# A change to a kernel

A Trainium2 kernel in Tile. Each change is traced through the code before it is run; then its result is given, and at the end why.

## The inputs

From the reference program:

~~~python
D_MODEL = 1024
BATCH = 1
SEQ = 1024
DEPTH = 2
NORM_EPS = 1e-5
N_EVEN = (DEPTH + 1) // 2
N_ODD = DEPTH // 2
POOL_WINDOWS = (2, 4, 8, 16)
N_POOL_GROUPS = len(POOL_WINDOWS)
POOL_WIDTH = D_MODEL
POOL_GC = POOL_WIDTH // N_POOL_GROUPS
CONV_WIDTH = D_MODEL
CONV_K = 3
EVEN_WIDTH = POOL_WIDTH + CONV_WIDTH
EVEN_IN = POOL_WIDTH + 3 * CONV_WIDTH + EVEN_WIDTH
HEAD_DIM = 64
N_HEADS = D_MODEL // HEAD_DIM
N_KV_HEADS = 2
GROUP = N_HEADS // N_KV_HEADS
ATTN_WIDTH = N_HEADS * HEAD_DIM
KV_WIDTH = N_KV_HEADS * HEAD_DIM
ODD_IN = ATTN_WIDTH + 2 * KV_WIDTH + ATTN_WIDTH
WINDOW = 128
Q_BLOCK = 128
ROPE_THETA = 500000.0
ROT_DIMS = HEAD_DIM // 4
kernel_name = "hybrid_pool_shortconv_swa_sink_trunk"
_first_inputs = setup_inputs
~~~

The reference program's inputs, by name, type and shape:

~~~text
x: float32 [1, 1024, 1024]
positions: int32 [1, 1024]
norm_g: float32 [2, 1024]
w_in_even: float32 [1, 1024, 6144]
w_pool: float32 [1, 4, 256, 256]
pool_scale: float32 [1, 1024]
conv_w: float32 [1, 3, 1024]
w_out_even: float32 [1, 2048, 1024]
w_in_odd: float32 [1, 1024, 2304]
b_in_odd: float32 [1, 2304]
attn_sinks: float32 [1, 16]
w_out_odd: float32 [1, 1024, 1024]
b_out_odd: float32 [1, 1024]
final_norm_g: float32 [1024]
~~~

## The kernel

This version passes the check below. Parts that the changes do not touch are left out, as marked.

~~~python
import contextlib
from fractions import Fraction
import concourse.bass as bass
import concourse.tile as tile
from concourse import mybir
from concourse.masks import make_identity
from concourse._compat import with_exitstack
F32 = mybir.dt.float32
F32R = mybir.dt.float32r
BF16 = mybir.dt.bfloat16
I32 = mybir.dt.int32
AF = mybir.ActivationFunctionType
ALU = mybir.AluOpType
AX = mybir.AxisListType
PSUM = bass.MemoryType.PSUM
P = 128
D = 1024
S = 1024
KT = D // P
NB = S // P
HALF = 512
WINDOWS = (2, 4, 8, 16)
HD = 64
NH = 16
EPS = 1e-5
NEG = -3.0e38
INV_FREQ = (1.0, 0.1939227432012558, 0.03760603070259094, 0.007292664609849453,
            0.0014142135623842478, 0.00027424818836152554, 5.3182957344688475e-05,
            1.0313385246263351e-05)
WARM = 8
W_BUFS = 9
T3_BUFS = 14
LEAD = 3
AHEAD = 6
AHEAD1 = 9
WO_FIRST = [(0, 0), (1, 0), (0, 1), (1, 1)]
WO_PLAN = {(1, 0, 0): [(0, 2)], (1, 0, 2): [(1, 2)], (1, 0, 4): [(0, 3)], (1, 0, 6): [(1, 3)]}
STEPS = (1, 3, 4, 6)
PI_DIGITS = "3.14159265358979323846264338327950288419716939937510582097494459230781640628620899"
C_G1, C_G2, C_PS, C_W0, C_W1, C_W2, C_BZ, C_BO, C_BQ = (8 * i for i in range(9))
NCOL = 72
def _turn_pieces(n, bits):
    rest = 1 / (2 * Fraction(PI_DIGITS))
    step = Fraction(1, 2) ** (bits + 2)
    out = []
    for _ in range(n):
        q = round(rest / step)
        out.append(float(q * step))
        rest -= q * step
        step /= 2 ** bits
    return out
def _sin_cos_coeffs():
    pi = Fraction(PI_DIGITS)
    s, c, fact = [], [], Fraction(1)
    for n in range(0, 16):
        if n:
            fact *= n
        t = pi ** n / fact * (-1) ** (n // 2)
        (s if n % 2 else c).append(float(t))
    return s[:7], c[:8]
@with_exitstack
def trunk(ctx, tc, x, xT, g1, pos, cols, w_in, w_pool, w_out, w_l1, b_kv, sinks, w_o, g_fin, out):
    nc = tc.nc
    mm, tr = nc.tensor.matmul, nc.tensor.transpose
    act = nc.scalar.activation
    tt, stt, ts = nc.vector.tensor_tensor, nc.vector.scalar_tensor_tensor, nc.vector.tensor_scalar
    ptt = nc.gpsimd.tensor_tensor
    const = ctx.enter_context(tc.tile_pool(name="const", bufs=1))
# ... lines 69 to 72 left out
    q_dram = tc.dram_tile([2, HD, NH, S], F32, name="q_dram")
    z_dram = tc.dram_tile([KT, P, S], F32, name="z_dram")
    pools = {}
    turn = [0]
    def psA(name=None):
        if "l1" in pools:
            return pools["ps"].tile([P, HALF], F32, name=pools["l1"], bufs=4)
        turn[0] += 1
        return pools["ps"].tile([P, HALF], F32, name=name or ("psA", "psD")[turn[0] % 2], bufs=2)
    def psB(dtype=F32):
        return pools["ps"].tile([P, HALF], dtype, name="psB", bufs=4)
    colt = const.tile([P, NCOL], F32, name="colt")
    ident = const.tile([P, P], F32, name="ident")
    make_identity(nc, ident)
    identr = const.tile([P, P], F32R, name="identr")
    nc.vector.tensor_copy(out=identr, in_=ident)
    ones = const.tile([P, P], F32, name="ones")
    nc.gpsimd.memset(ones, 1.0)
    onesr = const.tile([P, P], F32R, name="onesr")
    nc.vector.tensor_copy(out=onesr, in_=ones)
    warm = const.tile([P, 1], F32, name="warm")
    act(out=warm, in_=ones[:, 0:1], func=AF.Silu)
    umask = const.tile([P, 1, P], I32, name="umask")
# ... lines 96 to 98 left out
    cinv = const.tile([P, 16], F32, name="cinv")
    for i in range(16):
        nc.gpsimd.memset(cinv[:, i:i + 1], 1.0 / (i + 1))
    rcol0 = const.tile([P, NB], F32, name="rcol0")
    rcol1 = const.tile([P, NB], F32, name="rcol1")
    def col(base, i):
        return colt[:, base + i:base + i + 1]
    def rsqrt_mean(pool, out_ap, sums, n, part=None):
        v = pool.tile([P, 8], F32, name="rs_v", bufs=2)[:, :n]
        y = pool.tile([P, 8], F32, name="rs_y", bufs=2)[:, :n]
        a = pool.tile([P, 8], F32, name="rs_a", bufs=2)[:, :n]
        if n == 1:
            h = pool.tile([P, 1], F32, name="rs_h", bufs=2)
            for dst, c in ((v, 1.0), (h, -0.5)):
                ts(out=dst, in0=sums, scalar1=part, scalar2=c / D, op0=ALU.add, op1=ALU.mult)
        else:
            ts(out=v, in0=sums, scalar1=1.0 / D, scalar2=EPS, op0=ALU.mult, op1=ALU.add)
        ts(out=y.bitcast(I32), in0=v.bitcast(I32), scalar1=-0.5, scalar2=float(0x5F3759DF),
           op0=ALU.mult, op1=ALU.add)
        for it in range(3):
            z = out_ap if it == 2 else y
            if n == 1:
                ts(out=a, in0=y, scalar1=y, scalar2=h, op0=ALU.mult, op1=ALU.mult)
                ts(out=z, in0=a, scalar1=1.5, scalar2=y, op0=ALU.add, op1=ALU.mult)
            else:
                tt(out=a, in0=y, in1=y, op=ALU.mult)
                stt(out=a, in0=a, scalar=-0.5, in1=v, op0=ALU.mult, op1=ALU.mult)
                stt(out=z, in0=a, scalar=1.5, in1=y, op0=ALU.add, op1=ALU.mult)
    def diag_r(rcol, s):
        r = rcol[:, 4 * s:4 * s + 4]
        rh = const.tile([P, 4], F32R, name="rh", bufs=2)
        rl = const.tile([P, 4], F32, name="rl", bufs=2)
        nc.vector.tensor_copy(out=rh, in_=r)
        tt(out=rl, in0=r, in1=rh.bitcast(F32), op=ALU.subtract)
        dg = wp.tile([P, 2, 4, P], F32R, name="W")
        for i, v in enumerate((rh.bitcast(F32), rl)):
            tt(out=dg[:, i], in0=ident.unsqueeze(1).to_broadcast([P, 4, P]),
               in1=v.unsqueeze(2).to_broadcast([P, 4, P]), op=ALU.mult)
        return dg
    def spread_r(dg, bank):
        for i in range(2):
            mm(bank, lhsT=onesr, rhs=dg[:, i], start=(i == 0), stop=(i == 1))
        return bank
    def col_sums(acc):
        bank = psB()
        for b in range(4):
            mm(bank[:, 2 * b:2 * b + 2], lhsT=acc[:, b * P:(b + 1) * P], rhs=ones[:, 0:2],
               start=True, stop=True)
        return bank[:, 0:8].rearrange("p (b x) -> p b x", x=2)[:, :, 0]
    def split(dst_h, dst_l, src, sub=tt):
        nc.scalar.copy(out=dst_h, in_=src)
        sub(out=dst_l, in0=src, in1=dst_h.bitcast(F32), op=ALU.subtract)
    def mm3(dst, parts):
        n = len(parts)
        for i, (ah, al, bh, bl) in enumerate(parts):
            mm(dst, lhsT=ah, rhs=bh, start=(i == 0), stop=False)
            mm(dst, lhsT=ah, rhs=bl, start=False, stop=False)
            mm(dst, lhsT=al, rhs=bh, start=False, stop=(i == n - 1))
    def hs(s):
        return slice(s * HALF, (s + 1) * HALF)
    cos = const.tile([P, NB, 1, 8], F32, name="cos")
    sin = const.tile([P, NB, 1, 8], F32, name="sin")
    def rope_tables(pr):
        def rt(name, dtype=F32):
            return pr.tile([P, NB, 8], dtype, name=name)
        posi = pr.tile([P, NB], I32, name="posi")
        nc.sync.dma_start(out=posi, in_=pos)
        posf = pr.tile([P, NB, 1], F32, name="posf")
# ... lines 167 to 171 left out
        nc.vector.tensor_copy(out=ah, in_=ang)
        tt(out=al, in0=ang, in1=ah.bitcast(F32), op=ALU.subtract)
        MAGIC = 1.5 * 2.0 ** 23
        tq, tr_, tf = rt("tq"), rt("tr_"), rt("tf")
        def frac(dst, src):
            ts(out=tr_, in0=src, scalar1=MAGIC, scalar2=None, op0=ALU.add)
            ts(out=tr_, in0=tr_, scalar1=-MAGIC, scalar2=None, op0=ALU.add)
            tt(out=dst, in0=src, in1=tr_, op=ALU.subtract)
        first = True
        pieces = _turn_pieces(5, 12)
        for i, c in enumerate(pieces):
            for a in ((ah.bitcast(F32), al) if i < 4 else (ah.bitcast(F32),)):
                ts(out=tq, in0=a, scalar1=c, scalar2=None, op0=ALU.mult)
                for _ in range(2 if i < 2 else 1):
                    frac(tq, tq)
                if first:
                    nc.vector.tensor_copy(out=tf, in_=tq)
                    first = False
                else:
                    tt(out=tf, in0=tf, in1=tq, op=ALU.add)
        frac(tf, tf)
        f2, sn, cn = rt("f2"), rt("sn"), rt("cn")
        tt(out=f2, in0=tf, in1=tf, op=ALU.mult)
        cs_, cc_ = _sin_cos_coeffs()
        for dst, co in ((sn, cs_), (cn, cc_)):
            ts(out=dst, in0=f2, scalar1=co[-1], scalar2=None, op0=ALU.mult)
            for c in co[-2:0:-1]:
                stt(out=dst, in0=dst, scalar=c, in1=f2, op0=ALU.add, op1=ALU.mult)
        stt(out=sn, in0=sn, scalar=cs_[0], in1=tf, op0=ALU.add, op1=ALU.mult)
        ts(out=cn, in0=cn, scalar1=1.0, scalar2=None, op0=ALU.add)
        stt(out=sin[:, :, 0, :], in0=sn, scalar=2.0, in1=cn, op0=ALU.mult, op1=ALU.mult)
        tt(out=sn, in0=sn, in1=sn, op=ALU.mult)
        ts(out=cos[:, :, 0, :], in0=sn, scalar1=-2.0, scalar2=1.0, op0=ALU.mult, op1=ALU.add)
    sink = const.tile([P, NH], F32, name="sink")
    nsink = const.tile([P, NH], F32, name="nsink")
    bkv = const.tile([P, 256], F32, name="bkv")
    def small_loads():
        nc.sync.dma_start(out=bkv, in_=b_kv.to_broadcast([P, 256]))
        nc.sync.dma_start(out=sink, in_=sinks.to_broadcast([P, NH]))
        ts(out=nsink, in0=sink, scalar1=-1.0, scalar2=None, op0=ALU.mult)
    wp = ctx.enter_context(tc.tile_pool(name="wp", bufs=W_BUFS, side="right"))
    p0 = tc.alloc_tile_pool(name="l0", bufs=4, side="right")
    def W(shape, dtype=F32):
        return wp.tile(shape, dtype, name="W")
    def T():
        return p0.tile([P, 16 + S], F32, name="T", bufs=4)
    def t3(dtype=F32):
        return pools["t3"].tile([P, HALF], dtype, name="t3", bufs=pools.get("t3n", T3_BUFS))
    KP = [P, KT, P]
    units = [w_out[m, kh] for s in range(2) for m in range(8) for kh in range(2)]
    raws, done = [], []
    def load_to(n):
        while len(raws) < min(n, len(units)):
            raws.append(W(KP))
            nc.sync.dma_start(out=raws[-1], in_=units[len(raws) - 1])
    def split_to(n):
        load_to(n)
        while len(done) < min(n, len(units)):
            h, lo = W(KP, F32R), W(KP, F32R)
            split(h, lo, raws[len(done)])
            done.append([(h[:, k, :], lo[:, k, :]) for k in range(KT)])
    taken = [0]
    def take(ahead=1):
        i = taken[0]
        taken[0] += 1
        split_to(i + 1 + ahead)
        load_to(i + 3 + ahead)
        return done[i]
    ordered = contextlib.ExitStack()
    def order():
        ordered.enter_context(tc.manual_schedule(
            engines={mybir.EngineType.Activation, mybir.EngineType.DVE, mybir.EngineType.SP}))
    order_ = ("A11", "S2", "S1", "S3", "A12", "A22", "S4")
    class Strassen:
        def __init__(self, src, pairs, first, c_dram, bank, s1, u2, keep0):
# ... lines 247 to 251 left out
            pr += [(i, n) for i in range(first, len(pairs)) for n in order_]
            if keep0 is False:
                for i in range(first - 1):
                    pr.remove((i, "S4"))
                    pr.insert(pr.index((i + 1, "S2")) + 1, (i, "S4"))
            self.prods, self.at = pr, {p: i for i, p in enumerate(pr)}
            self.wraw, self.wsum, self.whl, self.ops = {}, {}, {}, {}
            self.prepared, self.lead, self.made = 0, 0, {}
            self.kept, self.c_bank, self.ahead = {}, {}, {}
            self.store, self.rest, self.defer = nc.sync.dma_start, None, False
        def load_w(self, i, j):
            self.wraw[i, j] = W(KP)
            nc.sync.dma_start(out=self.wraw[i, j], in_=self.src[self.pairs[i][j]])
        def load_for(self, n):
            if n < len(self.prods):
                i, what = self.prods[n]
                if what == "A11":
                    self.load_w(i, 0)
                if i < self.first and what == "S2":
                    self.load_w(i, 0)
                    self.load_w(i, 1)
        def prepare_to(self, n):
            while self.prepared < min(n, len(self.prods)):
                at_ = self.prepared
                i, what = self.prods[at_]
                self.prepared += 1
                ahead = at_ < 2 * self.first
                wraw = self.wraw
                a11, a12 = wraw[i, 0][:, 0:4], wraw[i, 0][:, 4:8]
# ... lines 281 to 284 left out
                if what == "S2":
                    self.wsum[i] = s1 = self.s1(i)
                    tt(out=s1, in0=a21, in1=a22, op=ALU.add)
                    tt(out=a21, in0=a11, in1=a21, op=ALU.subtract)
                    tt(out=a11, in0=s1, in1=a11, op=ALU.subtract)
                if what == "S4":
                    tt(out=a12, in0=a12, in1=a11, op=ALU.subtract)
                src = a11 if what in ("A11", "S2") else a12 if what in ("A12", "S4") else \
                    a21 if what == "S3" else a22 if what == "A22" else self.wsum[i]
                hl = W([P, 2, 4, P], F32R)
                split(hl[:, 0], hl[:, 1], src)
                self.whl[i, what] = hl
                if ahead:
                    if at_ + 2 < 2 * self.first:
                        self.load_for(at_ + 2)
                    elif at_ + 1 == 2 * self.first:
                        self.load_for(2 * self.first)
                elif i + 1 < len(self.pairs):
                    if what == "A12" or i < self.first and what == "S3":
                        self.load_w(i + 1, 0)
                    if what == "A22":
                        self.load_w(i + 1, 1)
        def product(self, dst, i, what, b, start=True):
            self.prepare_to(self.at[i, what] + 1 + self.lead)
            w, x = self.whl[i, what], self.ops[b]
            for k in range(4):
                for n, (hw, hx) in enumerate(((0, 0), (0, 1), (1, 0))):
                    mm(dst, lhsT=w[:, hw, k], rhs=x[hx][:, k], start=start and k + n == 0,
                       stop=k == 3 and n == 2, skip_group_check=not start)
        def go_ahead(self, *steps):
            for st in steps:
# ... lines 316 to 321 left out
                nc.scalar.copy(out=t, in_=self.c_bank[i])
                if i or not self.keep0:
                    self.store(out=self.c_dram[i, j], in_=t)
                    t = self.c_dram[i, j]
# ... lines 326 to 329 left out
        def pair(self, i, outs, c11, steps=((),) * 5, after=lambda: None):
            bank, product = self.bank, self.product
            def run(n):
                for f in steps[n]:
                    f()
            if i < self.first:
                p1, c = self.ahead[i, 0], self.ahead[i, 1]
                if i or not self.keep0:
                    p1, c = t3(), t3()
                    for j, t in enumerate((p1, c)):
                        nc.sync.dma_start(out=t, in_=self.ahead[i, j])
                c11(c)
            else:
                p1 = t3()
                b1 = bank()
                product(b1, i, "A11", "B11")
                nc.scalar.copy(out=p1, in_=b1)
            o12, o21, o22 = outs
            u2_ = self.u2(i)
            b2 = bank()
            product(b2, i, "S2", "T2")
            tt(out=u2_, in0=b2, in1=p1, op=ALU.add)
            self.finish_pair()
            run(0)
            b3 = bank()
            product(b3, i, "S1", "T1")
            run(1)
            b2 = bank()
            product(b2, i, "S3", "T3")
            tt(out=p1, in0=b2, in1=u2_, op=ALU.add)
            tt(out=o22, in0=b3, in1=p1, op=ALU.add)
            run(2)
            if i >= self.first:
                product(b1, i, "A12", "B21", False)
                c11(b1)
            b4 = bank()
            product(b4, i, "A22", "T4")
            tt(out=o21, in0=b4, in1=p1, op=ALU.add)
            run(3)
            def rest():
                product(b3, i, "S4", "B22", False)
                tt(out=o12, in0=b3, in1=u2_, op=ALU.add)
                run(4)
                after()
            if self.defer:
                self.rest = rest
            else:
                rest()
        def finish_pair(self):
            if self.rest:
                self.rest, f = None, self.rest
                f()
    def cast(o, src, ks):
        return [lambda k=k: nc.scalar.copy(out=o[0][:, k], in_=src[:, k]) for k in ks]
    def low(o, src, ks):
        return [lambda k=k: tt(out=o[1][:, k], in0=src[:, k], in1=o[0][:, k].bitcast(F32),
                               op=ALU.subtract) for k in ks]
    def combine(out, a, b, op, ks):
        return [lambda k=k: tt(out=out[:, k], in0=a[:, k], in1=b[:, k], op=op) for k in ks]
    HK = (slice(0, 2), slice(2, 4))
    def run(steps):
        for f in steps:
            f()
    ps0 = tc.alloc_tile_pool(name="ps0", bufs=8, space=PSUM)
    bp = tc.alloc_tile_pool(name="bp", bufs=1)
    def bank():
        return ps0.tile([P, HALF], F32, name="b")
    U, Z, CH, BZ = ({} for _ in range(4))
    pairs = []
    def add(d, i, m0, m1):
        d[i] = len(pairs)
        pairs.append((m0, m1))
    for g in range(4):
        add(U, g, 2 * g, 2 * g + 1)
        for j in (2 * g, 2 * g + 1):
            if j % 2 and g:
                add(Z, g, 32 + 2 * g, 33 + 2 * g)
            add(CH, j, 16 + j, 24 + j)
# ... lines 408 to 410 left out
    st0 = Strassen(w_in, pairs, AHEAD, c_dram, bank,
                   lambda i: pools["t3"].tile([P, 4, P], F32, name="S1", bufs=2) if i else
                   T()[:, 0:HALF].rearrange("p (k c) -> p k c", c=P),
                   lambda i: t3() if i else T()[:, 0:HALF], True)
    ops, pair, go_ahead = st0.ops, st0.pair, st0.go_ahead
    for n in ("T1", "B22", "B21", "T3", "T2", "B11"):
        ops[n] = tuple([bp.tile([P, 4, HALF], F32R, name=f"{n}{'hl'[i]}") for i in range(2)])
    yp = tc.alloc_tile_pool(name="yp", bufs=1)
    xp = tc.alloc_tile_pool(name="xp", bufs=1, side="right")
    Y = {n: yp.tile([P, 4, HALF], F32, name=f"y{n}") for n in ("11", "21", "12", "22")}
    wu = const.tile([P, 128], F32, name="wu")
    nc.vector.memset(wu, 0.0)
    wu = wu.bitcast(BF16)
    def warm_up(n):
        wb = bank()
        for _ in range(n):
            mm(wb[:, 0:256], lhsT=wu[:, 0:P], rhs=wu, start=True, stop=True)
    order()
    ss = const.tile([P, NB], F32, name="ss0")
    xb = {}
    gB = W([P, D])
    def load_x(b):
        xb[b] = T()[:, 0:D] if b < 4 else xp.tile([P, D], F32, name=f"x{b}")
        nc.sync.dma_start(out=xb[b], in_=x[b * P:(b + 1) * P, :])
    def square(b):
        act(out=W([P, D], BF16), in_=xb[b], func=AF.Square, accum_out=ss[:, b:b + 1])
    def normed(b):
        stt(out=xb[b], in0=xb[b], scalar=rcol0[:, b:b + 1], in1=gB, op0=ALU.mult, op1=ALU.mult)
    def turned(b):
        s, bb = divmod(b, 4)
        for kh in range(2):
            bk = bank()
            for i in range(4):
                k = 4 * kh + i
                tr(bk[:, i * P:(i + 1) * P], xb[b][:, k * P:(k + 1) * P], ident)
            (nc.vector.tensor_copy if kh and b < 4 else nc.scalar.copy)(
                out=Y[f"{kh + 1}{s + 1}"][:, :, bb * P:(bb + 1) * P],
                in_=bk.rearrange("p (k c) -> p k c", c=P))
    b11, b12, b21, b22 = Y["11"], Y["12"], Y["21"], Y["22"]
# ... lines 450 to 482 left out
    tp = tc.alloc_tile_pool(name="tp", bufs=1, side="right", reuse_waits="tile")
    ops["T4"] = tuple([tp.tile([P, 4, HALF], F32R, name=f"T4{'hl'[i]}") for i in range(2)])
    run(combine(b12, b22, b12, ALU.subtract, HK))
    run(cast(ops["T3"], b12, HK))
    go_ahead(combine(b11, b12, b11, ALU.add, HK),
             cast(ops["T2"], b11, HK) + low(ops["T3"], b12, HK),
             low(ops["T2"], b11, HK),
             combine(b12, b22, b11, ALU.subtract, HK) + cast(ops["B22"], b22, HK),
             cast(ops["T1"], b12, HK) + combine(b21, b21, b11, ALU.subtract, HK),
             cast(ops["T4"], b21, HK) + low(ops["T1"], b12, HK),
             low(ops["T4"], b21, HK), low(ops["B22"], b22, HK))
    ordered.close()
    yp.release()
    pools["t3"] = tc.alloc_tile_pool(name="bt", bufs=1, reuse_waits="tile")
    st0.lead = LEAD
    spilled, last = [], []
    def spill(f, s, t):
        spilled.append(nc.sync.dma_start(out=o_dram[f, s], in_=t))
    def windows(ua, w):
        src, first, step = ua, 0, 1
        sa, sb = T(), None
        dst = sa
        while step < w:
            first += step
            if src is not ua:
                sb = sb or T()
                dst = sb if src is sa else sa
            tt(out=dst[:, first:], in0=src[:, first:], in1=src[:, first - step:16 + S - step],
               op=ALU.add)
            src, step = dst, 2 * step
        tt(out=src[:, 16:16 + w - 1], in0=src[:, 16:16 + w - 1], in1=cinv[:, 0:w - 1],
           op=ALU.mult)
        tt(out=src[:, 16:16 + w - 1], in0=src[:, 16:16 + w - 1], in1=ua[:, 16:16 + w - 1],
           op=ALU.subtract)
        stt(out=src[:, 16 + w - 1:], in0=src[:, 16 + w - 1:], scalar=1.0 / w,
            in1=ua[:, 16 + w - 1:], op0=ALU.mult, op1=ALU.subtract)
        return src
    def parts(src):
        res = []
        for s in range(2):
            h, lo = t3(F32R), t3(F32R)
            split(h, lo, half(src, s))
            res.append((h, lo))
        return res
    def half(t, s):
        return t[:, 16 + s * HALF:16 + (s + 1) * HALF]
    def silu_(dst, src):
        act(out=dst, in_=src, func=AF.Silu)
    def z_pair(i):
        o = [[t3(), t3()], [t3(), t3()]]
        pair(i, (o[0][1], o[1][0], o[1][1]), lambda b1: silu_(o[0][0], b1))
        for d in range(2):
            for s in range(2):
                if d or s:
                    silu_(o[d][s], o[d][s])
        return o
    def load_mix(g):
        raw = W([P, 2, 256])
        nc.sync.dma_start(out=raw, in_=w_pool[g])
        hl = W([P, 2, 2, 256], F32R)
        split(hl[:, 0], hl[:, 1], raw)
        return hl
    def mix(g, o, pl):
        w = load_mix(g)
        for s in range(2):
            for d in range(2):
                f = 2 * g + d
                dst = bank()
                mm3(dst, [(w[:, 0, c, d * P:(d + 1) * P], w[:, 1, c, d * P:(d + 1) * P],
                           pl[c][s][0], pl[c][s][1]) for c in range(2)])
                stt(out=o[d][s], in0=dst, scalar=col(C_PS, f), in1=o[d][s],
                    op0=ALU.mult, op1=ALU.mult)
                spill(f, s, o[d][s])
    def u_pair(g):
        ua = [T(), T()]
        for t in ua:
            nc.gpsimd.memset(t[:, 0:16], 0.0)
        pair(U[g], (half(ua[0], 1), half(ua[1], 0), half(ua[1], 1)),
             lambda c: nc.scalar.copy(out=half(ua[0], 0), in_=c))
        return [windows(t, WINDOWS[g]) for t in ua]
    def ch_pair(j):
        c0, c1, h0, h1_ = (t3() for _ in range(4))
        pair(CH[j], (c1, h0, h1_), lambda c: nc.scalar.copy(out=c0, in_=c))
        cu = T()
        nc.gpsimd.memset(cu[:, 0:16], 0.0)
        tt(out=half(cu, 0), in0=c0, in1=h0, op=ALU.mult)
        tt(out=half(cu, 1), in0=c1, in1=h1_, op=ALU.mult)
        v = T()
        act(out=v[:, 0:S], in_=cu[:, 16:16 + S], func=AF.Copy, scale=col(C_W2, j))
        stt(out=v[:, 0:S], in0=cu[:, 15:15 + S], scalar=col(C_W1, j), in1=v[:, 0:S],
            op0=ALU.mult, op1=ALU.add)
        stt(out=v[:, 0:S], in0=cu[:, 14:14 + S], scalar=col(C_W0, j), in1=v[:, 0:S],
            op0=ALU.mult, op1=ALU.add)
        return v
    def bz_pair(j, v):
        f = 8 + j
        b0, b1_, z0, z1 = (t3() for _ in range(4))
        pair(BZ[j], (b1_, z0, z1),
             lambda c: tt(out=b0, in0=c, in1=v[:, 0:HALF], op=ALU.mult))
        tt(out=b1_, in0=b1_, in1=v[:, hs(1)], op=ALU.mult)
# ... lines 583 to 590 left out
    def gated(g, src):
        pl = [parts(t) for t in src]
        mix(g, z_pair(Z[g]), pl)
    for g in range(4):
        src = u_pair(g)
        for j in (2 * g, 2 * g + 1):
            if j % 2 and g:
                gated(g, src)
            v = ch_pair(j)
            bz_pair(j, v)
        if g == 0:
            gated(g, src)
            with tc.tile_pool(name="rope", bufs=1) as pr, tc.issue_after(spilled[-1].ins):
                rope_tables(pr)
                small_loads()
    split_to(1)
    pools["t3"].release()
    ps0.release()
    tp.release()
    bp.release()
    big = ctx.enter_context(tc.tile_pool(name="big", bufs=16, reuse_waits="tile"))
    ps = tc.alloc_tile_pool(name="ps", bufs=4, space=PSUM, reuse_waits="tile")
    pools["ps"] = ps
    def U2(dtype=F32R):
        return big.tile([P, 2, HALF], dtype, name="U")
    late = []
    r0 = tc.alloc_tile_pool(name="r0", bufs=16, reuse_waits="tile")
    def operands(s, raw):
        res = []
        for f in range(0, 16, 2):
            h, lo = U2(), U2()
            for i in range(2):
                t = raw(f + i)
                split(h[:, i, :], lo[:, i, :], t)
                res.append((h[:, i, :], lo[:, i, :]))
            if s == 0 and f == 4:
                split_to(2)
        return res
# ... lines 629 to 631 left out
    for f in range(15):
        raw0[f] = r0.tile([P, HALF], F32, name="r")
        nc.sync.dma_start(out=raw0[f], in_=o_dram[f, 0])
        if f == 7:
            load_to(2)
    oHL = operands(0, lambda f: raw0[f])
    spill(15, 1, last[1])
    r0.release()
    p0.release()
    yp = tc.alloc_tile_pool(name="y1", bufs=1, reuse_waits="tile")
    Y = {n: yp.tile([P, 4, HALF], F32, name=f"y{n}") for n in ("11", "21", "12", "22")}
    misc = tc.alloc_tile_pool(name="misc", bufs=1, side="right", reuse_waits="tile")
    bq_ = tc.alloc_tile_pool(name="b1", bufs=1, reuse_waits="tile")
    ops1 = {n: tuple([bq_.tile([P, 4, HALF], F32R, name=f"{n}{'hl'[i]}") for i in range(2)])
            for n in ("B11", "B21")}
    def t2():
        return misc.tile([P, HALF], F32, name="t2", bufs=4)
    def T2():
        return misc.tile([P, HALF], F32, name="T", bufs=4)
    def raw1(f):
        t = misc.tile([P, HALF], F32, name="raw", bufs=6)
        nc.sync.dma_start(out=t, in_=o_dram[f, 1])
        return t
    def put_aside(s, m, h1):
        hT = T2()
        nc.vector.transpose(out=hT, in_=h1.rearrange("p (r j) -> p j r", j=16))
        nc.sync.dma_start(
            out=h1_dram[s, 4 * m:4 * m + 4].rearrange("i (r j) c -> (i r) (j c)", j=16), in_=hT)
    rrow = [None, None]
    def stats1(s, acc):
        rsqrt_mean(const, rcol1[:, 4 * s:4 * s + 4], col_sums(acc), 4)
        rrow[s] = diag_r(rcol1, s)
    def spread1(s):
        dg, rrow[s] = rrow[s], misc.tile([P, HALF], F32, name="rrow", bufs=1)
        nc.scalar.copy(out=rrow[s], in_=spread_r(dg, psB()))
    def normed1(s, y):
        rb = rrow[s].unsqueeze(1).to_broadcast([P, 2, HALF])
        return [lambda k=k: tt(out=y[:, k], in0=y[:, k], in1=rb, op=ALU.mult) for k in HK]
    acc = None
    for s in range(2):
        for m in range(8):
            xin = T2()
            nc.sync.dma_start(out=xin, in_=xT[m * P:(m + 1) * P, hs(s)])
            if s == m == 0:
                sp_order.close()
            dst = psA()
            for kh in range(2):
                w = take()
                for k in range(KT):
                    f = 8 * kh + k
                    mm(dst, lhsT=w[k][0], rhs=oHL[f][0], start=(f == 0), stop=False)
                    mm(dst, lhsT=w[k][0], rhs=oHL[f][1], start=False, stop=False)
                    mm(dst, lhsT=w[k][1], rhs=oHL[f][0], start=False, stop=(f == 15))
            if s == 1:
                y, o = (Y["11"], ops1["B11"]) if m < 4 else (Y["21"], ops1["B21"])
                if m == 0:
                    stats1(0, acc)
                elif m == 1:
                    spread1(0)
                elif m in (2, 5):
                    run(normed1(0, y))
                elif m in (3, 6):
                    run(cast(o, y, HK) + low(o, y, HK))
            if s == 0 and m == 7:
                oHL = operands(1, raw1)
            h1 = t2()
            tt(out=h1, in0=dst, in1=xin, op=ALU.add)
            act(out=Y[f"{m // 4 + 1}{s + 1}"][:, m % 4], in_=h1, func=AF.Copy, scale=col(C_G2, m))
            hb = t2()
            act(out=hb, in_=h1, func=AF.Identity, bias=col(C_BO, m))
            if m == 0:
                acc = misc.tile([P, HALF], F32, name="acc", bufs=2)
                act(out=acc, in_=h1, func=AF.Square)
            else:
                act(out=xin, in_=h1, func=AF.Square)
                tt(out=acc, in0=acc, in1=xin, op=ALU.add)
            put_aside(s, m, hb)
    st1 = Strassen(w_l1, [(8, 9)] + [(2 * i, 2 * i + 1) for i in (0, 1, 2, 3, 5, 6, 7, 8)],
                   AHEAD1, c1_dram, lambda: pools["ps"].tile([P, HALF], F32, name="b"),
                   lambda i: keep.tile([P, 4, P], F32, name="S1", bufs=1), lambda i: t3(), False)
    st1.ops.update(ops1)
    st1.load_for(0)
    st1.load_for(1)
    st1.prepare_to(2)
    ps.release()
    pools["ps"] = ctx.enter_context(tc.tile_pool(name="ps1", bufs=4, space=PSUM,
                                                 reuse_waits="tile"))
    pools["l1"] = "psB"
    y11, y12, y21, y22 = Y["11"], Y["12"], Y["21"], Y["22"]
    class Tiles:
        def __init__(self):
            self.t = [U2(), U2()]
        def __getitem__(self, ix):
            k = ix[1]
            return self.t[k.start // 2] if isinstance(k, slice) else self.t[k // 2][:, k % 2]
    o1 = st1.ops
    st1.store = nc.scalar.dma_start
    st1.go_ahead([], [lambda: stats1(1, acc)], [lambda: spread1(1)],
                 [lambda: run(normed1(1, y22) + normed1(1, y12))])
    misc.release()
    keep = ctx.enter_context(tc.tile_pool(name="keep", bufs=1, side="right", reuse_waits="tile"))
    kT = keep.tile([P, 4, S], F32R, name="kT")
    vtok = keep.tile([P, NB, P], F32, name="vtok")
    neg = keep.tile([P, 1], F32, name="neg")
    nc.gpsimd.memset(neg, NEG)
    tp = tc.alloc_tile_pool(name="tp1", bufs=1, side="right", reuse_waits="tile")
    for n in ("T2", "T1", "T3", "T4"):
        o1[n] = (Tiles(), Tiles())
    o1["B22"] = tuple([tp.tile([P, 4, HALF], F32R, name=f"B22{'hl'[i]}") for i in range(2)])
    st1.go_ahead(combine(y12, y22, y12, ALU.subtract, HK),
                 cast(o1["T3"], y12, HK) + combine(y11, y12, y11, ALU.add, HK),
                 cast(o1["T2"], y11, HK) + low(o1["T3"], y12, HK),
                 low(o1["T2"], y11, HK),
                 combine(y12, y22, y11, ALU.subtract, HK) + cast(o1["B22"], y22, HK),
                 cast(o1["T1"], y12, HK) + combine(y21, y21, y11, ALU.subtract, HK),
                 cast(o1["T4"], y21, HK) + low(o1["T1"], y12, HK),
                 low(o1["T4"], y21, HK), low(o1["B22"], y22, HK), [], [], [], [], [])
    bq_.release()
    yp.release()
    pools["t3"] = ctx.enter_context(tc.tile_pool(name="t3b", bufs=1, reuse_waits="tile"))
    pools["t3n"] = 12
    st1.lead = LEAD
    p1_ = tc.alloc_tile_pool(name="l1", bufs=2, reuse_waits="tile")
    kvt = {}
    st1.defer = True
    st1.pair(0, [kvt.setdefault(n, t3()) for n in ((0, 1), (1, 0), (1, 1))],
             lambda c: kvt.setdefault((0, 0), c))
    def rotary(x, n, b):
        x1, x2 = x[:, :, 0:8], x[:, :, 8:16]
        c = cos[:, b, :, :].to_broadcast([P, n, 8])
        s_ = sin[:, b, :, :].to_broadcast([P, n, 8])
        t = [p1_.tile([P, n, 8], F32, name=f"rot{i}", bufs=2) for i in range(4)]
        ptt(out=t[0], in0=x1, in1=c, op=ALU.mult)
        ptt(out=t[1], in0=x2, in1=s_, op=ALU.mult)
        ptt(out=t[2], in0=x2, in1=c, op=ALU.mult)
        ptt(out=t[3], in0=x1, in1=s_, op=ALU.mult)
        ptt(out=x1, in0=t[0], in1=t[1], op=ALU.subtract)
        ptt(out=x2, in0=t[2], in1=t[3], op=ALU.add)
    khl = {}
    def kv(b):
# ... lines 772 to 775 left out
        kk = p1_.tile([P, 2, 1, HD], F32, name="kk")
        tt(out=kk.rearrange("p a b d -> p (a b d)"), in0=bank[:, 0:P], in1=bkv[:, 0:P], op=ALU.add)
        tt(out=vtok[:, b, :], in0=bank[:, P:256], in1=bkv[:, P:256], op=ALU.add)
        rotary(kk[:, :, 0, :], 2, b)
        kh = p1_.tile([P, 2, 2, HD], F32R, name="kh", bufs=3)
        kl = p1_.tile([P, 2, 2, HD], F32R, name="kl", bufs=3)
        kd = kk.to_broadcast([P, 2, 2, HD])
        nc.scalar.copy(out=kh, in_=kd)
        tt(out=kl, in0=kd, in1=kh.bitcast(F32), op=ALU.subtract)
        khl[b] = (kh, kl)
    def transpose_k(b):
        kh, kl = khl.pop(b)
        bank = psB(F32R)
        for g in range(2):
            tr(bank[:, 2 * g * P:(2 * g + 1) * P], kh[:, g], identr)
            tr(bank[:, (2 * g + 1) * P:(2 * g + 2) * P], kl[:, g], identr)
        nc.scalar.copy(out=kT[:, :, b * P:(b + 1) * P],
                       in_=bank.rearrange("p (a c) -> p a c", c=P).bitcast(F32))
    tabs = []
    for i, src in enumerate((cos, sin)):
        ex = p1_.tile([P, NB, 8, NH], F32, name="ex")
        nc.gpsimd.tensor_copy(out=ex, in_=src.rearrange("p b o i -> p (b o) i").unsqueeze(3)
                              .to_broadcast([P, NB, 8, NH]))
        tab = p1_.tile([P, S], F32, name=f"tab{i}", bufs=1)
        for s in range(2):
            bk = psB()
            for bb in range(4):
                tr(bk[:, bb * P:(bb + 1) * P], ex[:, 4 * s + bb].rearrange("p i h -> p (i h)"),
                   ident)
            nc.scalar.copy(out=tab[:, hs(s)], in_=bk)
        tabs.append(tab)
    kv_steps = [lambda: kv(0), lambda: kv(1)]
    for b in range(NB):
        if b + 2 < NB:
            kv_steps.append(lambda b=b: kv(b + 2))
        kv_steps.append(lambda b=b: transpose_k(b))
    def between(n=5):
        return [[kv_steps.pop(0)] if kv_steps else [] for _ in range(n)]
    def q_store(t, s, x, biased):
        hi, lo = t3(F32R), t3()
        if biased:
            nc.scalar.copy(out=hi, in_=x)
            tt(out=lo, in0=x, in1=hi.bitcast(F32), op=ALU.subtract)
        else:
            act(out=hi, in_=x, func=AF.Identity, bias=col(C_BQ, t))
            stt(out=lo, in0=x, scalar=col(C_BQ, t), in1=hi.bitcast(F32), op0=ALU.add,
                op1=ALU.subtract)
        for j, o in enumerate((hi.bitcast(F32), lo)):
            (nc.sync if j else nc.scalar).dma_start(out=q_dram[j, 8 * t:8 * t + 8, :, hs(s)].rearrange(
                "i h c -> (i h) c"), in_=o)
    def turn_pair(s, x1, x2):
        c, sn = tabs[0][:, hs(s)], tabs[1][:, hs(s)]
        a, b, d = t3(), t3(), t3()
        stt(out=a, in0=x1, scalar=col(C_BQ, 0), in1=c, op0=ALU.add, op1=ALU.mult)
        stt(out=b, in0=x2, scalar=col(C_BQ, 1), in1=sn, op0=ALU.add, op1=ALU.mult)
        stt(out=d, in0=x2, scalar=col(C_BQ, 1), in1=c, op0=ALU.add, op1=ALU.mult)
        stt(out=x1, in0=x1, scalar=col(C_BQ, 0), in1=sn, op0=ALU.add, op1=ALU.mult)
        tt(out=a, in0=a, in1=b, op=ALU.subtract)
        tt(out=d, in0=d, in1=x1, op=ALU.add)
        q_store(0, s, a, True)
        q_store(1, s, d, True)
    def q_pair(i):
        o = {n: t3() for n in ((0, 1), (1, 0), (1, 1))}
        def done(s):
            if i:
                for j in range(2):
                    q_store(2 * i + j, s, o[j, s], False)
            else:
                kv_steps.insert(2 + 4 * s, lambda: turn_pair(s, o[0, s], o[1, s]))
        steps = between()
        steps[3].append(lambda: done(0))
        st1.pair(1 + i, [o[0, 1], o[1, 0], o[1, 1]], lambda c: o.setdefault((0, 0), c), steps,
                 lambda: done(1))
    for i in range(4):
        q_pair(i)
    for f in kv_steps:
        f()
    p1_.release()
    pe = ctx.enter_context(tc.tile_pool(name="pe", bufs=2, reuse_waits="tile"))
    woH, woL = [None] * 16, [None] * 16
    wo_raw = {}
    def fetch_wo(n, k2):
        wo_raw[n, k2] = W([P, 2, HALF])
        nc.sync.dma_start(out=wo_raw[n, k2], in_=w_o[n, k2])
    def load_wo(n, k2):
        if (n, k2) not in wo_raw:
            fetch_wo(n, k2)
        raw = wo_raw[n, k2]
        h, lo = U2(), U2()
        split(h, lo, raw)
        for i in range(2):
            woH[8 * n + 2 * k2 + i], woL[8 * n + 2 * k2 + i] = h[:, i], lo[:, i]
    def t4(dtype=F32):
        return t3(dtype).rearrange("p (h c) -> p h c", c=P)
    qraw, early = {}, {}
    def load_q(b, js):
        if (b, js) not in qraw and b < NB:
            qraw[b, js] = [t4(), t4()]
            for g, raw in enumerate(qraw[b, js]):
                h = 8 * g + 4 * js
                nc.sync.dma_start(out=raw, in_=q_dram[:, :, h:h + 4, b * P:(b + 1) * P].rearrange(
                    "a d h c -> (a d) h c"))
    def queries(b, js):
        if (b, js) in early:
            return early.pop((b, js))
        load_q(b, js)
        res = []
        for raw in qraw.pop((b, js)):
            t = pe.tile([P, HALF], F32R, name="qT", bufs=4)
            nc.scalar.copy(out=t, in_=raw.rearrange("p h c -> p (h c)"))
            res.append(t)
        load_q(*((b, 1) if js == 0 else (b + 1, 0)))
        return res
    pts = {}
    def scores(b, js, qT):
        cols_ = slice(8 * js, 8 * js + 8)
        smax = pe.tile([P, 8], F32, name="smax")
        den = pe.tile([P, 8], F32, name="den")
        res = [pe.tile([P, 4, P], F32, name=f"pt{js}", bufs=2) for _ in range(2)]
        um = umask.to_broadcast([P, 2, P])
        def pair(g, i2):
            bank = psB()
            bv = bank.rearrange("p (h c) -> p h c", c=256)
            at = 4 * g + 2 * i2
            for i in range(2):
                lq = qT[g][:, (2 * i2 + i) * P:(2 * i2 + i + 1) * P]
                lo, dst = (0, bv[:, i, P:256]) if b == 0 else ((b - 1) * P, bv[:, i, :])
                mm(dst, lhsT=lq, rhs=kT[:, 2 * g, lo:(b + 1) * P], start=True, stop=False)
                mm(dst, lhsT=lq, rhs=kT[:, 2 * g + 1, lo:(b + 1) * P], start=False, stop=True)
            if b == 0:
                nc.vector.copy_predicated(out=bv[:, :, P:256], mask=um,
                                          data=neg.unsqueeze(1).to_broadcast([P, 2, P]))
            else:
                nc.vector.copy_predicated(out=bv[:, :, P:256], mask=um, data=bv[:, :, 0:P])
            m = smax[:, at:at + 2]
            nc.vector.tensor_reduce(out=m, in_=bv[:, :, P:256], axis=AX.X, op=ALU.max)
            for i in range(2):
                h = 8 * js + at + i
                ts(out=m[:, i:i + 1], in0=m[:, i:i + 1], scalar1=-0.125, scalar2=nsink[:, h:h + 1],
                   op0=ALU.mult, op1=ALU.min)
                act(
                    out=res[g][:, 2 * i2 + i, :], in_=bv[:, i, P:256], func=AF.Exp, scale=0.125,
                    bias=smax[:, at + i:at + i + 1], accum_out=den[:, at + i:at + i + 1])
        def norm():
            es = pe.tile([P, 8], F32, name="es")
            tt(out=es, in0=sink[:, cols_], in1=smax, op=ALU.add)
            act(out=es, in_=es, func=AF.Exp)
            tt(out=es, in0=den, in1=es, op=ALU.add)
            nc.vector.reciprocal(out=es, in_=es)
            for g in range(2):
                ptt(out=res[g], in0=res[g],
                    in1=es[:, 4 * g:4 * g + 4].unsqueeze(2).to_broadcast([P, 4, P]), op=ALU.mult)
        def last():
            pair(1, 1)
            norm()
        return res, [lambda: pair(0, 0), lambda: pair(0, 1), lambda: pair(1, 0), last]
    z_out = []
    def gates():
        for at_, s_, c in z_out:
            act(out=c, in_=c, func=AF.Silu, bias=col(C_BZ, at_))
        for at_, s_, c in z_out:
            nc.scalar.dma_start(out=z_dram[at_, :, hs(s_)], in_=c)
        z_out.clear()
    def z_pair(i, steps, then=lambda: None):
        o = {n: t3() for n in ((0, 1), (1, 0), (1, 1))}
        def most():
            z_out.extend((2 * i + j, s_, o[j, s_]) for j, s_ in ((0, 0), (1, 1), (1, 0)))
            gates()
            then()
        steps[3].append(most)
        st1.pair(5 + i, [o[0, 1], o[1, 0], o[1, 1]], lambda c: o.setdefault((0, 0), c), steps,
                 lambda: z_out.append((2 * i, 1, o[0, 1])))
    vp = {}
    vals = [[[pe.tile([P, 3, HD], F32R, name=f"v{n}{i}{j}", bufs=1) for n in "hl"]
# ... lines 950 to 953 left out
    def values(b):
        for i in range(2 if b else 1):
            v = vtok[:, b, :]
            if i:
                v = pe.tile([P, P], F32, name="vd", bufs=1)
                ptt(out=v, in0=vtok[:, b, :], in1=vtok[:, b - 1, :], op=ALU.subtract)
            vp[b, i] = vals[i][b % (3 - i)]
            h, lo = (t[:, 0::2, :] for t in vp[b, i])
            split(h, lo, v.rearrange("p (g d) -> p g d", d=HD))
    zts, z_loads = {}, {}
    def load_z(b, js):
        if b < NB:
            zts[b, js] = zt = pe.tile([P, 4, P], F32, name="zt", bufs=2)
            z_loads[b, js] = nc.sync.dma_start(out=zt, in_=z_dram[4 * js:4 * js + 4, :, b * P:(b + 1) * P]
                              .rearrange("m p c -> p m c"))
# ... lines 969 to 985 left out
    def attend(b, js, terms):
        bank = psA("psA")
        for g in range(2):
# ... lines 989 to 991 left out
            for i, (v, p) in enumerate(ops):
                mm(bank, lhsT=v, rhs=p, start=(g == i == 0), stop=(g == 1 and i == len(ops) - 1))
        at = t4()
        tt(out=at, in0=bank.rearrange("p (j c) -> p j c", c=P), in1=zts.pop((b, js)), op=ALU.mult)
        if b or js:
            load_z(*((b, 1) if js == 0 else (b + 1, 0)))
        aH = pe.tile([P, 4, P], F32R, name="aH", bufs=3)
        aL = pe.tile([P, 4, P], F32R, name="aL", bufs=3)
        split(aH, aL, at)
        return aH, aL
    def weights_at(*at):
        for n, k2 in WO_PLAN.get(at, ()):
            load_wo(n, k2)
    def project(b, js, a, dst, parts, between, summed):
        for i in range(len(parts) * 4):
            n, c = parts[i // 4]
            kk = i % 4
            k = 4 * js + kk
            if i in STEPS and between:
                between.pop(0)()
            weights_at(b, js, i)
            o = dst[i // 4]
            mm(o, lhsT=a[0][:, kk, :], rhs=woH[8 * n + k][:, c], start=(k == 0), stop=False)
            mm(o, lhsT=a[0][:, kk, :], rhs=woL[8 * n + k][:, c], start=False, stop=False)
            mm(o, lhsT=a[1][:, kk, :], rhs=woH[8 * n + k][:, c], start=False, stop=(k == KT - 1))
            if js and kk == 3:
                summed(i // 4, slice(n * HALF + c.start, n * HALF + c.stop))
    def finish(b, h2, ss):
        r = pe.tile([P, 1], F32, name="rfin")
        if b == NB - 1:
            rsqrt_mean(const, r, ss[:, 2:3], 1, ss[:, 0:1])
            ts(out=h2[:, hs(1)], in0=h2[:, hs(1)], scalar1=r, scalar2=None, op0=ALU.mult)
            act(out=h2[:, hs(0)], in_=h2[:, hs(0)], func=AF.Copy, scale=r)
            for n in (1, 0):
                nc.sync.dma_start(out=out[b * P:(b + 1) * P, hs(n)], in_=h2[:, hs(n)])
            return
        rsqrt_mean(const, r, ss[:, 1:2], 1, ss[:, 0:1])
        act(out=h2, in_=h2, func=AF.Copy, scale=r)
        nc.scalar.dma_start(out=out[b * P:(b + 1) * P, :], in_=h2)
# ... lines 1031 to 1041 left out
    for js in range(2):
# ... lines 1043 to 1045 left out
        steps = [[f] for f in fs] + [[lambda js=js, t=terms: prev.append(attend(0, js, t[0]))]]
        steps[0 if js else 2].append(lambda js=js, t=terms: t.setdefault(0, probs(0, js)))
        if js:
            for at_, f, i in ((0, fetch_wo, 0), (1, fetch_wo, 1), (1, fetch_wo, 2),
                              (2, fetch_wo, 3), (2, load_wo, 0), (3, load_wo, 1),
                              (3, load_wo, 2), (4, load_wo, 3)):
                steps[at_].append(lambda f=f, i=i: f(*WO_FIRST[i]))
            steps[2].append(lambda: early.update({(2, 0): queries(2, 0)}))
        z_pair(2 + js, steps, lambda js=js: load_z(0, js))
# ... lines 1055 to 1058 left out
    end = ctx.enter_context(tc.tile_pool(name="end", bufs=1, side="right", reuse_waits="tile"))
    gfin = end.tile([P, D], F32, name="gfin")
    for b in range(1, NB + 1):
# ... lines 1062 to 1064 left out
        a, dst = [], []
        def summed(i, c):
            junk = dst[i]
            tt(out=h2[:, c], in0=dst[i], in1=h2[:, c], op=ALU.add)
            act(out=junk, in_=h2[:, c], func=AF.Square, accum_out=ss[:, i:i + 1])
            if i == 0:
                ts(out=ss[:, 0:1], in0=ss[:, 0:1], scalar1=D * EPS, scalar2=None, op0=ALU.add)
            ptt(out=h2[:, c], in0=h2[:, c], in1=gfin[:, c], op=ALU.mult)
            if last and i == 1:
                tt(out=ss[:, 0:1], in0=ss[:, 0:1], in1=ss[:, 1:2], op=ALU.add)
        for js in range(2):
            steps = []
            if js == 0:
# ... lines 1078 to 1085 left out
                ss = pe.tile([P, 3], F32, name="ss")
# ... lines 1087 to 1092 left out
            if js == 0:
                dst = [psA("psD") for _ in range(2)]
                if last:
                    dst = [dst[0], dst[1][:, 0:256], psB()[:, 0:256]]
            project(b, js, prev[js], dst, thirds if last else halves, steps, summed)
            for f in steps:
                f()
# ... lines 1100 to 1103 left out
def tile_trunk(tc, *args):
    with tc.manual_schedule(engines={mybir.EngineType.PE}):
        trunk(tc, *args)
def kernel(**inputs):
# ... lines 1108 to 1112 left out
    def stationary(w):
        k, n = w.shape
        return f(w.reshape(k // P, P, n // P, P).transpose(2, 1, 0, 3))
    def cols(v):
        return v.reshape(-1, P).T
# ... lines 1118 to 1140 left out
    }
    nc = bacc.Bacc("TRN2", target_bir_lowering=False, num_devices=1)
    args = [nc.dram_tensor(k, v.shape, mybir.dt.from_np(v.dtype), kind="ExternalInput").ap()
            for k, v in arrays.items()]
    o = nc.dram_tensor("out", (S, D), F32, kind="ExternalOutput").ap()
# ... lines 1146 to 1150 left out
~~~

## The check

Each version is built for the chip and then run in the instruction-level simulator with its race detector on. The run must end, and the outputs must be finite and agree with the reference within bounds. A version can fail by a data race, a semaphore race, a deadlock, NaN or inf, wrong values, a read of memory that it has not written, or a refusal by the build. The simulator fills memory that was never written with NaN and refuses most reads of bytes that still belong to an earlier tile. Tile gives a tile its slot at its first write; tiles of one tag take their slots in the order in which the code first writes them, while other ready work may be reordered; a deadlock over slots is found when the kernel is built.

## Change 1, to the kernel above

~~~diff
--- before.py
+++ after.py
@@ -677,11 +677,12 @@
             dst = psA()
             for kh in range(2):
                 w = take()
-                for k in range(KT):
+                ks = [(k, n) for k in range(KT) for n in range(3)] if s or m or kh else \
+                    [(k, n) for k in range(KT) for n in (0, 2)] + [(k, 1) for k in range(KT)]
+                for k, n in ks:
                     f = 8 * kh + k
-                    mm(dst, lhsT=w[k][0], rhs=oHL[f][0], start=(f == 0), stop=False)
-                    mm(dst, lhsT=w[k][0], rhs=oHL[f][1], start=False, stop=False)
-                    mm(dst, lhsT=w[k][1], rhs=oHL[f][0], start=False, stop=(f == 15))
+                    mm(dst, lhsT=w[k][int(n == 2)], rhs=oHL[f][int(n == 1)],
+                       start=(f == n == 0), stop=(f == 15 and n == 2))
             if s == 1:
                 y, o = (Y["11"], ops1["B11"]) if m < 4 else (Y["21"], ops1["B21"])
                 if m == 0:
@@ -825,15 +826,13 @@
                 "i h c -> (i h) c"), in_=o)
     def turn_pair(s, x1, x2):
         c, sn = tabs[0][:, hs(s)], tabs[1][:, hs(s)]
-        a, b, d = t3(), t3(), t3()
-        stt(out=a, in0=x1, scalar=col(C_BQ, 0), in1=c, op0=ALU.add, op1=ALU.mult)
-        stt(out=b, in0=x2, scalar=col(C_BQ, 1), in1=sn, op0=ALU.add, op1=ALU.mult)
-        stt(out=d, in0=x2, scalar=col(C_BQ, 1), in1=c, op0=ALU.add, op1=ALU.mult)
-        stt(out=x1, in0=x1, scalar=col(C_BQ, 0), in1=sn, op0=ALU.add, op1=ALU.mult)
-        tt(out=a, in0=a, in1=b, op=ALU.subtract)
-        tt(out=d, in0=d, in1=x1, op=ALU.add)
-        q_store(0, s, a, True)
-        q_store(1, s, d, True)
+        def step(t, f1, f2, op):
+            a, b = t3(), t3()
+            stt(out=a, in0=x1, scalar=col(C_BQ, 0), in1=f1, op0=ALU.add, op1=ALU.mult)
+            stt(out=b, in0=x2, scalar=col(C_BQ, 1), in1=f2, op0=ALU.add, op1=ALU.mult)
+            tt(out=a, in0=a, in1=b, op=op)
+            q_store(t, s, a, True)
+        return [lambda: step(0, c, sn, ALU.subtract), lambda: step(1, sn, c, ALU.add)]
     def q_pair(i):
         o = {n: t3() for n in ((0, 1), (1, 0), (1, 1))}
         def done(s):
@@ -841,7 +840,8 @@
                 for j in range(2):
                     q_store(2 * i + j, s, o[j, s], False)
             else:
-                kv_steps.insert(2 + 4 * s, lambda: turn_pair(s, o[0, s], o[1, s]))
+                for at_, f in zip((2, 5), turn_pair(s, o[0, s], o[1, s])):
+                    kv_steps.insert(at_ + 4 * s, f)
         steps = between()
         steps[3].append(lambda: done(0))
         st1.pair(1 + i, [o[0, 1], o[1, 0], o[1, 1]], lambda c: o.setdefault((0, 0), c), steps,
~~~

### Trace

1. Hunks in order.
   - Hunk 1, `w_out` product: for s=m=kh=0 the 24 matmuls into `dst` (one `psA` bank) are reordered. Operands come from `w[k]` (tag `W`) and `oHL` (tag `U`), and start/stop are rewritten.
   - Hunk 2, `turn_pair`: three `t3` tiles and an in-place write of `x1` become two closures with two `t3` tiles each. Both read `tabs`, `x1` and `x2`, and both store to `q_dram`.
   - Hunk 3, `q_pair`: one insert into `kv_steps` at 2 + 4s becomes two, at 2 + 4s and then 5 + 4s.

2. Hunk 1, operands. `w[k][int(n == 2)]` and `oHL[f][int(n == 1)]` give n=0: high·high, n=1: high weight·low input, n=2: low weight·high input. Those are the three old products. For s=m=kh=0 the list holds (0,0),(0,2),(1,0),(1,2)…(7,0),(7,2) and then (0,1)…(7,1). That is 16+8 = 24 entries, each product once.

3. Hunk 1, flags. Does `f == n == 0` fire exactly once, and first? It means f==0 and n==0. For kh=0 this is the first list entry, and for kh=1 f is at least 8. Stop needs f==15 and n==2, which is the last entry of the ordinary list at kh=1. The Trainium skill's PSUM page says the first matmul of a group clears the bits and later ones accumulate where the bit is set. The first matmul writes all 512 columns of `dst`, so the remaining 47 add. Only fp32 rounding order changes.

4. Hunk 1, slots. PE follows program order under `manual_schedule`. Does the first sweep need something produced only after a blocked PE instruction? `operands(0, …)` writes 8 pairs of `U2`, 16 tiles against `bufs=16`, all before this loop in the code. The low halves are simply read later. `take()` returns `done[0]`, whose high and low tiles were both written by `split`. The same tiles stay live until the same block ends, so no extra `W` or `U` slot is demanded. The new names `ks` and `n` are trunk-level. `cast` and `low` have their own parameter `ks`, and the comprehensions have their own scope. This closes.

5. Hunk 2, arithmetic. Step 0: a=(x1+q0)·c, b=(x2+q1)·sn, a−b. Step 1: a=(x1+q0)·sn, b=(x2+q1)·c, a+b. These are the old `a` and `d`. `x1` is no longer overwritten, so splitting in time is harmless to it. `stt` and `tt` on SBUF fp32 operands on VectorE are legal. `q_store(t, s, a, True)` covers t=0 and t=1.

6. Is `x1` a PSUM bank that may be reused before the second step? `st1` has 1+8 = 9 pairs and `AHEAD1 = 9`, so i < first always holds and `c11(c)` hands over a `t3` tile loaded from DRAM. The operand lives in SBUF, under tag `t3`.

7. Hunk 3, the queue by hand. Initially there are 16 entries: kv0,kv1,kv2,tk0,kv3,tk1,kv4,tk2,kv5,tk3,kv6,tk4,kv7,tk5,tk6,tk7.
   - q_pair(0): `between()` pops kv0,kv1,kv2,tk0,kv3, leaving 11. `done(0)` runs in `run(3)` and inserts at 2 and 5, giving tk1,kv4,A0,tk2,kv5,B0,tk3,kv6,tk4,kv7,tk5,tk6,tk7 (13).
   - q_pair(1): `between()` runs first and pops tk1,kv4,A0,tk2,kv5, leaving 8: B0,tk3,kv6,tk4,kv7,tk5,tk6,tk7. Then `self.finish_pair()` runs the deferred `rest` of q_pair(0), whose `after` is `done(1)`. Inserts go at 6 and 9. A1 lands before tk6, making 9 entries, and index 9 then appends B1: B0,tk3,kv6,tk4,kv7,tk5,A1,tk6,tk7,B1 (10).
   - q_pair(2) pops B0,tk3,kv6,tk4,kv7.
   - q_pair(3) pops tk5,A1,tk6,tk7,B1, exactly five. B1 is therefore `steps[4]`, and `kv_steps` is empty.

8. When does `steps[4]` of q_pair(3) run? `run(4)` sits inside `def rest()`. With `st1.defer = True`, `pair` only executes `self.rest = rest`. It is called by the next pair's `self.finish_pair()`. After the q loop the printed code is `for f in kv_steps: f()`, over an empty list, and then `p1_.release()` and `pe = ctx.enter_context(…)`. No `finish_pair` stands between them. The next `st1.pair` belongs to a `z_pair`, defined and called below. So B1 is emitted after `p1_` is released.

9. What does B1 read? `step(1, sn, c, ALU.add)` reads `tabs[0][:, hs(1)]` and `tabs[1][:, hs(1)]`, and `tab = p1_.tile([P, S], F32, name=f"tab{i}", bufs=1)` is a tile of the released pool. Evaluating the slices early in `turn_pair` yields access patterns only; the reading instructions are still the `stt` calls in B1.

10. Did the old order have this? There q_pair(1) left tk3,kv6,tk4,kv7,tk5,tk6,TP1,tk7. q_pair(2) took five and q_pair(3) took tk6,TP1,tk7 in slots 0 to 2, with slots 3 and 4 empty. The last table read was in `run(1)`, before the release. The deferred `rest` of q_pair(3) read neither table. The extra queue entries moved a table reader into the deferred slot.

11. What owns the bytes by then? `pe` is opened directly after `p1_.release()` on the same side, and `vals`, the `qT` tiles and the score tiles come from it. Some of their first writes stand in the code before the z pair that drains the rest (the exact lines are partly left out). The 8 KiB per partition of the two tabs lies in space given up at the release.

12. `t3` occupancy: 12 slots. `x1` and `x2` of s=0 live from q_pair(0) to `steps[0]` of q_pair(2), longer than before, while each step now takes two temporaries instead of three. Those of s=1 live on into the z phase and share slots with `load_q` tiles. A slot cycle there is conceivable, since `pe` tiles may wait for tabs whose last reader waits for a `t3` slot. The left-out lines prevent closing it.

13. Weighing. Hunk 1 and the arithmetic of hunk 2 hold. The likely fault is B1 reading `tab0` and `tab1` after their pool is released. The expected first failure is a read of memory belonging to another tile. A slot deadlock at build, or a refusal of the late access, is the next likeliest form.

Verdict before the run: it reads memory that it has not written, or goes out of bounds (chance of passing: 4 in 100).

### Result

The version deadlocked.

~~~text
DeadlockException: Deadlock detected!
Tile t3_6420 (needed by I-6422, InstTensorTensor from kernel.py::819) is waiting for a slot of tag 't3' (without tag= or offset=, a tile's tag is its name) of pool 't3b' (bufs=12); all of that tag's slots are held by t3_6004, t3_6006, t3_6117, t3_6118, t3_6119, t3_6121, t3_6286, t3_6287, t3_6288, t3_6291, t3_6414, t3_6419.
Tile W_6675 (needed by I-6676, InstTensorCopy from kernel.py::149) is waiting for a slot of tag 'W' (without tag= or offset=, a tile's tag is its name) of pool 'wp' (bufs=9); all of that tag's slots are held by W_6469, W_6472, W_6487, W_6490, W_6553, W_6576, W_6614, W_6657, W_6660.
Tile b_6574 (needed by I-6579, InstMatmult from kernel.py::312) is waiting for a slot of tag 'b' (without tag= or offset=, a tile's tag is its name) of pool 'ps1' (bufs=4); all of that tag's slots are held by b_6355, b_6425, b_6468, b_6548.
If the tiles on a line above must be live at the same time, raise bufs= for their tag or give some of them another tag.
  line 1146, in kernel: with tile.TileContext(nc) as tc:
~~~

## Trying a fix

Line 819 is the `lo` subtraction in `q_store`, so I-6422 wants `lo` (t3_6420) in the first `step(0, …)`, run in `steps[2]` of `q_pair(1)`. Counted from the code, the twelve holders are two `kvt` tiles (6004, 6006), all four `o` tiles of `q_pair(0)` (6117, 6118, 6119, 6121), `o[1, 1]`, `p1`, `c` and `u2_` of `q_pair(1)` (6286, 6287, 6288, 6291), `a` (6414) and `hi` (6419). The old code finished with 6121 and 6118 before storing: ten less two, plus `a`, `d`, `hi`, `lo`, is twelve. The second `step` closure needs both again in `q_pair(2)`, hence thirteen. The `W` and `b` lines follow from the stall. A repair must consume both inputs in the first entry. Step 8's late `B1` also needs mending: twenty entries fill every slot, the deferred one included.

~~~diff
--- before.py
+++ after.py
@@ -827,11 +827,16 @@
     def turn_pair(s, x1, x2):
         c, sn = tabs[0][:, hs(s)], tabs[1][:, hs(s)]
-        def step(t, f1, f2, op):
-            a, b = t3(), t3()
-            stt(out=a, in0=x1, scalar=col(C_BQ, 0), in1=f1, op0=ALU.add, op1=ALU.mult)
-            stt(out=b, in0=x2, scalar=col(C_BQ, 1), in1=f2, op0=ALU.add, op1=ALU.mult)
-            tt(out=a, in0=a, in1=b, op=op)
-            q_store(t, s, a, True)
-        return [lambda: step(0, c, sn, ALU.subtract), lambda: step(1, sn, c, ALU.add)]
+        held = []
+        def turn_both():
+            a, b, d = t3(), t3(), t3()
+            stt(out=a, in0=x1, scalar=col(C_BQ, 0), in1=c, op0=ALU.add, op1=ALU.mult)
+            stt(out=b, in0=x2, scalar=col(C_BQ, 1), in1=sn, op0=ALU.add, op1=ALU.mult)
+            stt(out=d, in0=x2, scalar=col(C_BQ, 1), in1=c, op0=ALU.add, op1=ALU.mult)
+            stt(out=x1, in0=x1, scalar=col(C_BQ, 0), in1=sn, op0=ALU.add, op1=ALU.mult)
+            tt(out=a, in0=a, in1=b, op=ALU.subtract)
+            tt(out=d, in0=d, in1=x1, op=ALU.add)
+            held.append(d)
+            q_store(0, s, a, True)
+        return [turn_both, lambda: q_store(1, s, held.pop(), True)]
     def q_pair(i):
         o = {n: t3() for n in ((0, 1), (1, 0), (1, 1))}
@@ -843,5 +848,5 @@
                 for at_, f in zip((2, 5), turn_pair(s, o[0, s], o[1, s])):
                     kv_steps.insert(at_ + 4 * s, f)
-        steps = between()
+        steps = between(4 if i == 3 else 5) + [[]]
         steps[3].append(lambda: done(0))
         st1.pair(1 + i, [o[0, 1], o[1, 0], o[1, 1]], lambda c: o.setdefault((0, 0), c), steps,
~~~

The first entry frees both inputs before its store, so the peak returns to twelve. The second entry keeps only `d`; the counts up to its store reach eleven when the deferred `o12` is written and twelve in the following `q_store`, whose tiles drain by DMA. `between(4)` leaves `B1` for the final `for f in kv_steps` loop, before `p1_.release()`, and it reads no table. `kv(7)` moves into a deferred slot, still before the release. The risk is the zero margin at twelve. Chance of passing: 87 in 100.

The patched version passed the check.

The run confirms that the slot cycle is gone and that the patched version passes the check; it was not run on a chip. No run tested the `between(4)` hunk alone, so the late `B1` stays a reading of the code. In the patched code `B1` is only a store of `d` and reads no table, so `between(4)` is not needed against the late table read: doing all the arithmetic in the first entry already removes it. That two `kvt` tiles are still to be read rests on lines 772 to 775, which are left out; the message's list of holders agrees with it. Two phrases overreach. "A repair must consume both inputs in the first entry" is too strong: more slots, if they fit in SBUF, could also end the wait. "`kv(7)` moves into a deferred slot" was already true in the failing version. The patch cures the fault; it gives up the split of the arithmetic, keeping only the second store as a separate entry.

## Why change 1 failed

The deciding rule comes from the message and the section on the check: a `t3` tile needs one of `bufs=12` slots at its first write, and tiles of one tag are first written in code order. A tile still to be read by a later queued entry keeps its slot. Here `o21` and later tiles queue behind `lo`, so no later step that must first write a `t3` tile can free one. The `kvt` tiles wait for later `kv` steps, and PE, which keeps program order, stands at I-6579 for a bank before it reaches the last of them.

What protected the old `turn_pair` at the same place is that its arithmetic could be reordered. With ten slots held, `a` and `b` make twelve. The code first writes `d` before `a - b`, but `a - b` needs only `a` and `b`, and at this point only PE is held to program order. So `a - b` can run while `d` waits; it frees `b`, and `d` takes its slot.

On a chip. The build stops while the instructions are being ordered, so no program exists and nothing reaches a chip.

The trace in hindsight. Step 12 went wrong. It saw the s=0 tiles living longer, but set against that "two temporaries instead of three" and placed the conceivable cycle in the z phase, behind left-out lines. No count was made at the first closure, `steps[2]` of q_pair(1), though the printed `pair`, `q_store`, `kvt` and `pools["t3n"] = 12` allow one, once `kv(4)` to `kv(7)` are taken to read the two second-half `kvt` tiles. Step 5 holds for the value of `x1`, which is all that it looks at; the slot that `x1` keeps is a separate question.

Steps 8 to 11 trace the queue correctly: B1 is emitted after `p1_.release()` and reads `tabs`. Step 13 called it the likely fault, yet the build stopped earlier. No run shows what the late access would do: the patched version no longer makes it.

To carry over. When one step that consumes shared-pool tiles is split into two queued steps, count the pool's live tiles at each first write from the first new step to the second, including inputs now kept for the second. Fewer temporaries per step need not lower the peak if the inputs outlive the first stores.
